# A change to a kernel

A Trainium2 kernel in Tile. Each change is traced through the code before it is run; then its result is given, and at the end why.

## The inputs

From the reference program:

~~~python
D_MODEL = 1024
BATCH = 1
SEQ = 1024
DEPTH = 2
CHUNK = 64
QBLOCK = 64
N_EVEN = (DEPTH + 1) // 2
N_ODD = DEPTH // 2
A_HEADS = 8
A_HEAD_DIM = 64
A_WIDTH = A_HEADS * A_HEAD_DIM
IDX_HEADS = 16
IDX_DIM = 64
TOPK_MAX = 256
REL_BUCKETS = 32
REL_MAX_DIST = 128
B_GROUPS = 8
B_GROUP_DIM = 64
B_WIDTH = B_GROUPS * B_GROUP_DIM
B_CHUNK = 128
C_HEADS = 8
C_KEY_DIM = 128
C_VAL_DIM = 128
C_WIDTH = C_HEADS * C_VAL_DIM
D_FF = 2816
CONV_WIDTH = 3
EPS = 1e-6
AB_SPLITS = (A_WIDTH, A_WIDTH, A_WIDTH, IDX_HEADS * IDX_DIM, IDX_DIM, IDX_HEADS, B_WIDTH, B_WIDTH)
AB_IN = sum(AB_SPLITS)
C_SPLITS = (C_HEADS * C_KEY_DIM, C_HEADS * C_KEY_DIM, C_WIDTH, C_WIDTH)
C_IN = sum(C_SPLITS)
kernel_name = 'hybrid_dsa_gmlp_hgrn2_convffn'
F32 = jnp.float32
_drawn_inputs = setup_inputs
def setup_inputs(seed: int = 0) -> dict:
    key = jax.random.key(seed)
    ks = jax.random.split(key, 19)
    def nrm(k, shape, scale):
        return jax.random.normal(k, shape, F32) * scale
    def gain(k, shape):
        return 1.0 + 0.05 * jax.random.normal(k, shape, F32)
    return {
        'x': nrm(ks[0], (BATCH, SEQ, D_MODEL), 1.0),
        'rel_bias': nrm(ks[1], (REL_BUCKETS, A_HEADS), 0.5),
        'hgrn_lb': nrm(ks[2], (DEPTH, C_HEADS * C_KEY_DIM), 0.5),
        'mix_norm': gain(ks[3], (DEPTH, D_MODEL)),
        'ffn_norm': gain(ks[4], (DEPTH, D_MODEL)),
        'final_norm': gain(ks[5], (D_MODEL,)),
        'ab_w_in': nrm(ks[6], (N_EVEN, D_MODEL, AB_IN), D_MODEL ** -0.5),
        'ab_idx_k_norm': gain(ks[7], (N_EVEN, IDX_DIM)),
        'ab_gmlp_norm': gain(ks[8], (N_EVEN, B_WIDTH)),
        'ab_w_s': nrm(ks[9], (N_EVEN, B_GROUPS, B_CHUNK, B_CHUNK), B_CHUNK ** -0.5),
        'ab_b_s': 1.0 + nrm(ks[10], (N_EVEN, B_GROUPS, B_CHUNK), 0.02),
        'ab_w_out': nrm(ks[11], (N_EVEN, A_WIDTH + B_WIDTH, D_MODEL), (A_WIDTH + B_WIDTH) ** -0.5),
        'c_w_in': nrm(ks[12], (N_ODD, D_MODEL, C_IN), D_MODEL ** -0.5),
        'c_out_norm': gain(ks[13], (N_ODD, C_VAL_DIM)),
        'c_w_out': nrm(ks[14], (N_ODD, C_WIDTH, D_MODEL), C_WIDTH ** -0.5),
        'ffn_w_up': nrm(ks[15], (DEPTH, D_MODEL, 2 * D_FF), D_MODEL ** -0.5),
        'ffn_conv_w': nrm(ks[16], (DEPTH, CONV_WIDTH, 2 * D_FF), CONV_WIDTH ** -0.5),
        'ffn_conv_b': nrm(ks[17], (DEPTH, 2 * D_FF), 0.02),
        'ffn_w_down': nrm(ks[18], (DEPTH, D_FF, D_MODEL), D_FF ** -0.5),
    }
def setup_inputs(seed=0):
    import zlib
    import numpy as np
    out = dict(_drawn_inputs(seed))
    spreads = {}
    factors = {'ab_idx_k_norm': 200.0,
     'ab_gmlp_norm': 9.03,
     'ab_b_s': 19.579,
     'ffn_conv_b': 3.02,
     'rel_bias': 4.486,
     'hgrn_lb': 6.244,
     'ffn_norm': 2.921,
     'c_out_norm': 19.363}
    for name, (base, spread) in spreads.items():
        noise = np.random.default_rng([zlib.crc32(name.encode()), seed]).standard_normal(out[name].shape)
        drawn = base * np.exp(spread * noise) if base else spread * noise
        out[name] = __import__('jax').numpy.asarray(drawn.astype(out[name].dtype))
    for name, factor in factors.items():
        out[name] = (out[name] * factor).astype(out[name].dtype)
    return out
~~~

## The kernel

This version passes the check below. Parts that the changes do not touch are left out, as marked.

~~~python
from contextlib import ExitStack
import numpy as np
import concourse.bass as bass
import concourse.tile as tile
from concourse import bass_utils, mybir
from concourse._compat import with_exitstack
FT = mybir.dt.float32
FR = mybir.dt.float32r
BF = mybir.dt.bfloat16
I32 = mybir.dt.int32
AF = mybir.ActivationFunctionType
OP = mybir.AluOpType
PSUM = bass.MemoryType.PSUM
DRAM = bass.MemoryType.DRAM
P = 128
T = 1024
H = 512
D = 1024
KT = D // P
# ... lines 20 to 25 left out
C_Q, C_K, C_V, C_IQ, C_IK, C_U, C_G = 0, 512, 1024, 1536, 2560, 2640, 3152
# ... lines 27 to 31 left out
def trunk(ctx, tc, a, out):
    nc = tc.nc
    act, dve, pool, pe = nc.scalar, nc.vector, nc.gpsimd, nc.tensor
    def pool_(name, bufs, **kw):
        return tc.tile_pool(name=name, bufs=bufs, reuse_waits="tile", **kw)
    const = ctx.enter_context(tc.tile_pool(name="const", bufs=1, reuse_waits="tile"))
    wpool = ctx.enter_context(tc.tile_pool(name="wpool", bufs=1, reuse_waits="tile"))
    dram = ctx.enter_context(tc.tile_pool(name="dram", bufs=1, space=DRAM))
    mm_ps = ctx.enter_context(tc.tile_pool(name="mm_ps", bufs=2, space=PSUM, reuse_waits="tile"))
    ident = const.tile([P, P], FT, name="ident")
    nc.sync.dma_start(ident, a["c_ident"])
    ones = const.tile([P, P], FT, name="ones")
    dve.memset(ones, 1.0)
    ones_r = const.tile([P, P], FR, name="ones_r")
    dve.tensor_copy(ones_r, ones)
    mhalf = const.tile([P, 8], FT, name="mhalf")
    dve.memset(mhalf, -0.5)
    def bank():
        return mm_ps.tile([P, H], FT, name="bank")
    def pbank():
        return mm_ps.tile([P, H], FT, name="pbank")
    def f(ap):
        return ap.bitcast(FT)
    def weights(src, place, m=1024, on_pool=True):
        raw = wpool.tile([P, 1024], FT, name="raw", bufs=2)[:, 0:m]
        nc.sync.dma_start(place(raw), src)
        hi = wpool.tile([P, 1024], FR, name="whi", bufs=4)[:, 0:m]
        lo = wpool.tile([P, 1024], FR, name="wlo", bufs=4)[:, 0:m]
# ... lines 60 to 65 left out
    def w_cols(w, c0, n=P, on_pool=True):
        src = w.rearrange("(k p) c -> p k c", p=P)[:, :, c0:c0 + n]
        hi, lo = weights(src, lambda r: r.rearrange("p (k c) -> p k c", c=n), KT * n, on_pool)
        return hi.rearrange("p (k c) -> p k c", k=KT), lo.rearrange("p (k c) -> p k c", k=KT)
    def w_wide(w, c0):
        src = w.rearrange("(k p) c -> p k c", p=P)
        r = []
        for h in range(2):
            hi, lo = weights(src[:, 4 * h:4 * h + 4, c0:c0 + 256], lambda t: t.rearrange("p (k c) -> p k c", c=256))
            hv, lv = hi.rearrange("p (k c) -> p k c", c=256), lo.rearrange("p (k c) -> p k c", c=256)
            r += [(hv[:, k], lv[:, k]) for k in range(4)]
        return r
# ... lines 78 to 89 left out
    def columns(rows, name, dma=nc.scalar):
        n = sum(r.shape[0] for r in rows)
        st = const.tile([P, P], FT, name="cst")
        at = 0
# ... lines 94 to 96 left out
        pt = bank()
        pe.transpose(pt[:, 0:n], st[0:n, :], ident[0:n, 0:n])
        c = const.tile([P, n], FT, name="col_" + name)
# ... lines 100 to 102 left out
    xd = [dram.tile([P, T], FT, name=f"xd{k}") for k in range(KT)]
# ... lines 104 to 106 left out
    def tables():
        with tc.tile_pool(name="lbp", bufs=1, reuse_waits="tile") as lp:
# ... lines 109 to 116 left out
            dve.tensor_tensor(out=sm, in0=p0[:, 0:1], in1=p0[:, 1:2], op=OP.add)
            dve.reciprocal(sm, sm)
            dve.tensor_tensor(out=p0, in0=p0, in1=sm.to_broadcast([8, 2, P]), op=OP.mult)
            dve.tensor_tensor(out=lbo[:, 0:1], in0=p0[:, 0:1], in1=p0[:, 1:2], op=OP.add)
            dve.tensor_tensor(out=lbo[:, 0:1], in0=lbo[:, 0:1], in1=p0[:, 0:1], op=OP.subtract)
            dve.tensor_scalar(out=lbo[:, 1:2], in0=lbo[:, 0:1], scalar1=-1.0, scalar2=1.0, op0=OP.mult, op1=OP.add)
            for r in range(2):
                nc.sync.dma_start(lbd[r].rearrange("(k p) -> k p", p=P), lbo[:, r])
        with tc.tile_pool(name="tb", bufs=1) as tb:
# ... lines 126 to 130 left out
            for c in range(3):
                o = bank()
# ... lines 133 to 136 left out
    def pow_rstd(r, s, scale, eng=dve):
        n = r.shape[-1]
        eng.tensor_scalar(out=r, in0=s, scalar1=scale, scalar2=EPS, op0=OP.mult, op1=OP.add)
        pool.tensor_tensor(out=r, in0=r, in1=mhalf[:, 0:n], op=OP.pow)
    def rstd(acc, scale, npool):
        s = bank()
        for i in range(4):
            pe.matmul(s[:, i * P:(i + 1) * P], acc[:, i * P:(i + 1) * P], ones, start=True, stop=True)
        r = npool.tile([P, 4], FT, name="r4")
        pow_rstd(r, s.rearrange("p (i c) -> p i c", c=P)[:, :, 0], scale)
        return r
    def on_all(r, npool):
        rh, rl = (npool.tile([P, 4], FR, name=n) for n in ("r4h", "r4l"))
        dve.tensor_copy(rh, r)
        dve.tensor_tensor(out=rl, in0=r, in1=f(rh), op=OP.subtract)
        o = bank()
        for n, v in enumerate((rh, rl)):
            dg = npool.tile([P, H], FR, name=f"dg{n}", bufs=1)
            dve.tensor_tensor(out=dg.rearrange("p (i c) -> p i c", c=P), in0=ident.unsqueeze(1).to_broadcast([P, 4, P]),
# ... lines 156 to 178 stand in the diff
        return (big.tile([P, KT, H], FR, name=f"bhi{hf}"), big.tile([P, KT, H], FR, name=f"blo{hf}"))
    def fm(o, wt, src, cols):
        for k in range(KT):
            mm3(o, (wt[0][:, k], wt[1][:, k]), (src[0][:, k, cols], src[1][:, k, cols]), k == 0, k == KT - 1)
    def tmaj(o, wt, src, i):
        h_ = src[i // 4]
        c = slice(i % 4 * P, i % 4 * P + P)
        for k in range(KT):
            mm3(o, (h_[0][:, k, c], h_[1][:, k, c]), wt[k], k == 0, k == KT - 1)
    mix0 = ctx.enter_context(ExitStack())
    h = [pair(0), pair(1)]
    with pool_("xp", 1) as xp:
        mcol = columns([a["mix_norm"].rearrange("l (k p) -> (l k) p", p=P)], "m", nc.sync)
        g_mix = (mcol[:, 0:8], mcol[:, 8:16])
        xin = []
        for i in range(8):
            xin.append(xp.tile([P, D], FT, name="xin", bufs=8))
            (nc.sync, nc.scalar)[i % 2].dma_start(xin[i], a["x"][0, i * P:(i + 1) * P, :])
        for hf in range(2):
            dg = []
            for i in range(4):
                t = xp.tile([P, D], FT, name="xs", bufs=2)
                ss = xp.tile([P, 1], FT, name="ss", bufs=4)
                act.activation(t, xin[4 * hf + i], AF.Square, accum_out=ss)
                pow_rstd(ss, ss, 1.0 / D)
                dg.append(xp.tile([P, P], FT, name="dg", bufs=8))
                dve.tensor_scalar(out=dg[i], in0=ident, scalar1=ss, scalar2=None, op0=OP.mult)
            for k in range(KT):
                pt = bank()
                for i in range(4):
                    pe.matmul(pt[:, i * P:(i + 1) * P], xin[4 * hf + i][:, k * P:(k + 1) * P], dg[i], start=True, stop=True)
                g = g_mix[0][:, k:k + 1]
# ... lines 211 to 213 left out
        for hf in range(2):
            for k in range(KT):
# ... lines 216 to 223 left out
    g_ffn, g_fin = (gcol[:, 0:8], gcol[:, 8:16]), gcol[:, 16:24]
# ... lines 225 to 232 left out
    acc = [None, None] + [tri(P * (i + 1)) for i in range(2, 8)]
# ... lines 234 to 238 left out
    with tc.tile_pool(name="idx", bufs=1, reuse_waits="tile") as ip, tc.tile_pool(name="idx2", bufs=2, reuse_waits="tile") as ip2:
# ... lines 240 to 242 left out
        wt = w_cols(w_ab, C_IK, 80, on_pool=False)
        ikw = ip.tile([80, T], FT, name="ikw")
        for hf in range(2):
            o = pbank()
            fm(o[0:80, :], wt, h[hf], slice(0, H))
            act.activation(ikw[:, halves[hf]], o[0:80, :], AF.Copy)
        tm = ip.tile([P, 8, 80], FT, name="tm")
        for g in range(2):
            o = bank()
# ... lines 252 to 257 left out
        sq = ip.tile([P, 8, 64], FT, name="sq")
        dve.tensor_tensor(out=sq, in0=tm[:, :, 0:64], in1=tm[:, :, 0:64], op=OP.mult)
        ss = ip.tile([P, 8], FT, name="ss")
        dve.tensor_reduce(out=ss, in_=sq, axis=mybir.AxisListType.X, op=OP.add)
        pow_rstd(ss, ss, 1.0 / 64)
# ... lines 263 to 266 left out
        ka = ip.tile([P, T], FR, name="ka")
        kb = ip.tile([P, T], FR, name="kb")
        for g in range(2):
            o = bank()
            for i in range(4):
                pe.transpose(o[:, i * P:(i + 1) * P], ik2[:, 4 * g + i].rearrange("p s d -> p (s d)"), ident)
            for s, (h_, l_) in enumerate(((ka, kb), (kb, ka))):
                r = slice(64 * s, 64 * s + 64)
# ... lines 275 to 277 left out
        for m in range(8):
# ... lines 279 to 282 left out
            wt = w_cols(w_ab, C_IQ + m * P)
            qs = [ip2.tile([P, 768], FR, name=f"iq{e}") for e in range(2)]
            for hf, n in ((0, 256), (1, 512)):
                o = pbank()
                fm(o[:, 0:n], wt, h[hf], slice(H - n, H))
                c = slice(0, 256) if hf == 0 else slice(256, 768)
                for e in range(2):
                    r, z = slice(64 * e, 64 * e + 64), slice(64 - 64 * e, 128 - 64 * e)
                    act.activation(qs[e][r, c], o[r, 0:n], AF.Copy)
                    dve.tensor_tensor(out=qs[e][z, c], in0=o[r, 0:n], in1=f(qs[e][r, c]), op=OP.subtract)
            for i in range(2, 8):
                n = P * (i + 1)
                for e in range(2):
# ... lines 296 to 303 left out
                    if hd == 0:
                        dve.tensor_scalar(out=acc[i], in0=rl[:, 0:n], scalar1=iw[:, i, 0:1], scalar2=None, op0=OP.mult)
                    else:
                        dve.scalar_tensor_tensor(out=acc[i], in0=rl[:, 0:n], scalar=iw[:, i, hd:hd + 1], in1=acc[i],
                                                 op0=OP.mult, op1=OP.add)
        for i in range(2, 8):
            dve.memset(acc[i][0:64, i * P + 64:(i + 1) * P], NEG)
    vp = mix0.enter_context(tc.tile_pool(name="vp", bufs=1, reuse_waits="tile"))
    qd = [dram.tile([P, T], FT, name=f"qd{m}") for m in range(4)]
    kd = [dram.tile([P, T], FT, name=f"kd{m}") for m in range(4)]
    op0 = mix0.enter_context(pool_("op0", 1))
    def operands(hd, op, raws):
        m, e = hd // 2, hd % 2
        src_q, src_k = qd[m][64 * e:64 * e + 64, :], kd[m][64 * e:64 * e + 64, :]
        hi_ = slice(64, 128)
        sq, ka = (op.tile([P, T], FR, name=f"{n}{e}") for n in ("sq", "ska"))
        kb = op.tile([P, T], FR, name=f"skb{e}")
# ... lines 321 to 323 left out
        act.activation(sq, qq, AF.Copy, scale=-0.125)
        dve.scalar_tensor_tensor(out=sq[hi_], in0=qq[hi_], scalar=-0.125, in1=f(sq[hi_]), op0=OP.mult,
# ... lines 326 to 331 left out
        return sq, ka, kb
    def bias_of(hd, op):
        bias = op.tile([P, T], FT, name=f"bias{hd % 2}")
        nc.sync.dma_start(bias, bass.AP(ts_d[hd].tensor, ts_d[hd].offset + 127, [[1152, P], [1, T]]))
        return bias
    with pool_("gm2", 2) as gp2, pool_("gm", 1) as gp, pool_("bis", 2) as bp, pool_("up", 1) as up_:
# ... lines 338 to 342 left out
        for g in range(2):
            ws = gp2.tile([P, 4, P], FT, name="ws", bufs=1)
            nc.scalar.dma_start(ws, a["ab_w_s"][0, 4 * g:4 * g + 4].rearrange("g i j -> i g j"))
            o = bank()
# ... lines 347 to 353 left out
        for dst, c0 in ((vg, C_G), (u, C_U)):
            for c in range(2):
                wt = w_wide(w_ab, c0 + 256 * c)
                for hf in range(2):
                    o = twobank().rearrange("p (i n) -> p i n", n=256)
                    for i in range(4):
                        tmaj(o[:, i], wt, h, 4 * hf + i)
                    for i in (0, 2):
# ... lines 362 to 364 left out
                        act.activation(t, o[:, i:i + 2], AF.Square, scale=GELU_A)
                        act.activation(t, t, AF.Identity, bias=ones[:, 0:1])
                        pool.tensor_tensor(out=t, in0=t, in1=z, op=OP.mult)
                        act.activation(t, t, AF.Tanh, scale=GELU_B)
                        act.activation(t, t, AF.Identity, bias=ones[:, 0:1])
                        pool.tensor_tensor(out=z, in0=t, in1=z, op=OP.mult)
            if dst is vg:
                for i in range(8):
                    t = gp2.tile([P, 512], FT, name="gs", bufs=1)
                    act.activation(t, vg[:, i], AF.Square, accum_out=ss[:, i:i + 1])
                pow_rstd(ss, ss, 0.25 / 512, pool)
# ... lines 376 to 379 left out
        def spatial(g):
            o = bank()
            ov = o.rearrange("p (n c) -> p n c", c=64)
            pe.matmul(ov, wst[:, g], vg[:, :, 64 * g:64 * g + 64], start=True, stop=True)
            t = gp2.tile([P, 8, 64], FT, name="gs", bufs=1)
            act.activation(t, ov, AF.Identity, bias=bs[:, g:g + 1])
            pool.tensor_tensor(out=u[:, :, 64 * g:64 * g + 64], in0=t, in1=u[:, :, 64 * g:64 * g + 64], op=OP.mult)
        for m in range(4):
            for c0, dd in ((C_Q, qd), (C_K, kd)):
                wt = w_cols(w_ab, c0 + m * P)
                t = gp2.tile([P, T], FT, name="qk")
                o = twobank()
                for hf in range(2):
                    fm(o[:, halves[hf]], wt, h[hf], slice(0, H))
                act.activation(t, o, AF.Copy)
                nc.sync.dma_start(dd[m], t)
                spatial(2 * m + (dd is kd))
        v_t = vp.tile([P, 8, 512], FT, name="v_t")
        for c in range(2):
            wt = w_wide(w_ab, C_V + 256 * c)
            for hf in range(2):
                o = twobank().rearrange("p (i n) -> p i n", n=256)
                for i in range(4):
                    tmaj(o[:, i], wt, h, 4 * hf + i)
                act.activation(v_t[:, 4 * hf:4 * hf + 4, 256 * c:256 * c + 256], o, AF.Copy)
        ops = operands(0, op0, lambda: gp2.tile([P, T], FT, name="qk"))
# ... lines 406 to 410 left out
        def count(i, cand):
# ... lines 412 to 414 left out
            dve.tensor_scalar(out=junk[:, 0:n], in0=acc[i], scalar1=cand, scalar2=None, op0=OP.is_ge, op1=OP.add,
# ... lines 416 to 436 left out
        for i in range(2, 8):
# ... lines 438 to 440 left out
            r = gp2.tile([P, T], FT, name="qk")
            need = bp.tile([P, 1], FT, name="need")
            dve.tensor_scalar(out=g[:, 0:n], in0=acc[i], scalar1=t_, scalar2=None, op0=OP.is_gt, op1=OP.add, accum_out=need)
            dve.tensor_scalar(out=need, in0=need, scalar1=-1.0, scalar2=float(TOPK), op0=OP.mult, op1=OP.add)
            dve.tensor_scalar(out=e[:, 0:n], in0=acc[i], scalar1=t_, scalar2=None, op0=OP.is_equal)
            dve.tensor_tensor_scan(out=r[:, 0:n], data0=ones[:, 0:1].to_broadcast([P, n]), data1=e[:, 0:n], initial=0.0, op0=OP.mult, op1=OP.add)
            dve.scalar_tensor_tensor(out=e[:, 0:n], in0=r[:, 0:n], scalar=need, in1=e[:, 0:n], op0=OP.is_le, op1=OP.mult)
            dve.scalar_tensor_tensor(out=mask[i], in0=g[:, 0:n], scalar=-1.0, in1=e[:, 0:n], op0=OP.add, op1=OP.add)
# ... lines 449 to 452 left out
        for hf in range(2):
            for c in range(4):
                o = pbank() if c % 2 else bank()
# ... lines 456 to 458 left out
    with tc.tile_pool(name="at", bufs=1, reuse_waits="tile") as ap1, tc.tile_pool(name="at2", bufs=2, reuse_waits="tile") as ap2:
# ... lines 460 to 462 left out
        def line():
            turn[0] += 1
            return f(wpool.tile([P, T], FR, name="whi" if turn[0] % 2 else "wlo", bufs=4))
        def probabilities(sq, ka, kb, bias, i):
            n = P * (i + 1)
            s = twobank()
            for c0, cn in chunks(n):
                q_ = sq[:, i * P:i * P + P]
# ... lines 471 to 477 left out
            dve.tensor_tensor_reduce(out=l[:, 0:n], in0=s[:, 0:n], in1=bias[:, 896 - i * P:896 - i * P + n],
                                     scale=1.0, scalar=-NEG, op0=OP.add, op1=OP.min, accum_out=mn)
# ... lines 480 to 484 left out
        def transposed(hd, i, l):
            n = P * (i + 1)
            all_, pts = None if hd % 2 else tri(n), []
            for g in range(0, i + 1, 4):
                o = bank()
# ... lines 490 to 495 left out
                pts.append(pt)
            return pts
        def values(m, i, pts, o):
            ts = slice(i % 4 * P, i % 4 * P + P)
# ... lines 500 to 507 left out
        with tc.manual_schedule(engines={mybir.EngineType.PE}):
            for t in range(len(steps) + 3):
                if t < len(steps):
# ... lines 511 to 515 left out
                    if ii[0] == 0 and hd < 7:
                        ops = operands(hd + 1, ap1 if hd % 2 == 0 else op0,
                                       lambda: wpool.tile([P, T], FT, name="raw", bufs=2)) + (bias_of(hd + 1, ap1),)
                if 2 <= t < len(steps) + 2:
                    hd, ii = steps[t - 2]
                    for i in ii:
                        pts[hd, i] = transposed(hd, i, ls.pop((hd, i)))
                if t >= 3 and steps[t - 3][0] % 2:
                    hd, ii = steps[t - 3]
                    for i in ii:
                        if i % 4 == 0:
                            yo = pbank()
                        values(hd // 2, i, (pts.pop((hd - 1, i)), pts.pop((hd, i))), yo)
# ... lines 529 to 531 left out
    def out_proj(hf, w, y, place, rp, stored=False, between=None):
        for m in range(KT):
            if between and m in between:
                between[m]()
            wt = w_cols(w, m * P)
            xo = rp.tile([P, H], FT, name="xo", bufs=2)
            nc.scalar.dma_start(xo, xd[m][:, halves[hf]])
            o = pbank()
            fm(o, wt, y[hf], slice(0, H))
            dve.tensor_tensor(out=xo if stored else place(m), in0=o, in1=xo, op=OP.add)
            if stored:
                nc.sync.dma_start(xd[m][:, halves[hf]], xo)
    def ffn(l, xt, h, fp, dn_ps, after, first, filler):
# ... lines 545 to 547 left out
        halo = fp.tile([P, 2 * NJ, 2], FT, name="halo", bufs=1)
        def conv(c, wt, hf):
            o = pbank() if turn[0] % 2 else bank()
            turn[0] += 1
            fm(o, wt, h[hf], slice(0, H))
            y = fp.tile([P, H], FT, name="cy", bufs=4)
            act.activation(y, o, AF.Identity, scale=cw2[:, c:c + 1], bias=cb[:, c:c + 1])
            mac = lambda d, s_, w: dve.scalar_tensor_tensor(out=d, in0=s_, scalar=w[:, c:c + 1], in1=d, op0=OP.mult,
                                                            op1=OP.add)
# ... lines 557 to 564 left out
        def up(j, hfs, gs):
            wa = w_cols(wu, j * P)
            wb = w_cols(wu, DFF + j * P)
            ya = {hf: conv(j, wa, hf) for hf in hfs}
            for hf in hfs:
                yb = conv(NJ + j, wb, hf)
                act.activation(ya[hf], ya[hf], AF.Silu)
                dve.tensor_tensor(out=yb, in0=ya[hf], in1=yb, op=OP.mult)
                hi = fp.tile([P, H], FR, name="ghi", bufs=6)
                lo = fp.tile([P, H], FR, name="glo", bufs=6)
                act.activation(hi, yb, AF.Copy)
                pool.tensor_tensor(out=lo, in0=yb, in1=f(hi), op=OP.subtract)
                gs[hf].append((hi, lo))
        def down(js, hfs, gs):
            ws = [w_row(wd, j * P) for j in js]
            for hf in hfs:
                for m in range(KT):
                    o = dn_ps.tile([P, H], FT, name="dn")
                    c = slice(m * P, m * P + P)
# ... lines 584 to 605 stand in the diff
            hn = []
            for hf in range(2):
                if hf < first:
                    for k in range(KT):
                        nc.sync.dma_start(xt[hf][:, k], xd[k][:, halves[hf]])
# ... lines 611 to 643 stand in the diff
    hpp = mix1.enter_context(tc.tile_pool(name="hpp", bufs=2, reuse_waits="tile"))
    ex_pool = mix1.enter_context(tc.tile_pool(name="ex_pool", bufs=2, space=PSUM, reuse_waits="tile"))
    lv_pool = mix1.enter_context(tc.tile_pool(name="lv_pool", bufs=2, space=PSUM, reuse_waits="tile"))
    tmat = hc.tile([P, 832], FR, name="tmat")
    aft = hc.tile([P, P], FR, name="aft")
    for dst, src in ((tmat, a["c_tmat"]), (aft, a["c_after"])):
        raw = f(hpp.tile([P, 4, 256], FR, name="ll")).rearrange("p c n -> p (c n)")[:, 0:src.shape[1]]
        nc.scalar.dma_start(raw, src)
        act.copy(dst, raw)
    lmask = hc.tile([P, 7 * 64], I32, name="lmask")
    nc.scalar.dma_start(lmask, a["c_lmask"])
    gco = hc.tile([P, 1], FT, name="gco")
    dve.tensor_scalar(out=gco, in0=g_co, scalar1=0.25, scalar2=None, op0=OP.mult)
    yd = [dram.tile([P, T], FT, name=f"yd{k}") for k in range(6)]
    state = [None] * 8
    y = []
    odd = lambda ap: ap.rearrange("p (n two) -> p n two", two=2)[:, :, 1]
    second = lambda ap, w: ap.rearrange("p (b two w) -> p b two w", two=2, w=w)[:, :, 1]
    class Group:
        def __init__(self, hf, hp):
            self.hf, self.hp = hf, hp
            self.qs, self.gs, self.kT, self.gq, self.kh, self.oS, self.sq2 = ([None, None] for _ in range(7))
            self.wt = {}
        def silu(self, c0, e, nm, bufs, o=None):
            wt = w_cols(wc, c0 + (2 * self.hp + e) * P)
            o = pbank() if o is None else o
            fm(o, wt, h[self.hf], slice(0, H))
            t = hpp.tile([P, H], FT, name=f"{nm}{e}", bufs=bufs)
            act.activation(t, o, AF.Tanh, scale=0.5)
            dve.scalar_tensor_tensor(out=t, in0=t, scalar=1.0, in1=o, op0=OP.add, op1=OP.mult)
# ... lines 674 to 676 left out
        def gate(self, e):
            early = self is groups[7]
            self.gs[e] = self.silu(3072, e, "q" if early else "gt", 2 if early else 1)
        def wide(self, c0, n, o):
            if n == 0:
                self.wt[c0] = w_wide(wc, c0 + 256 * self.hp)
            for d in range(2):
                tmaj(o[:, 256 * d:256 * d + 256], self.wt[c0], h, 4 * self.hf + 2 * n + d)
            return o.rearrange("p (c n) -> p c n", c=2)
        def forget(self, n, o=None):
            if n == 0:
                self.lb = hpp.tile([P, 2, 256], FT, name="lb", bufs=1)
                for r in range(2):
                    nc.scalar.dma_start(self.lb[:, r], lbd[r:r + 1, 256 * self.hp:256 * self.hp + 256].to_broadcast([P, 256]))
                self.k_t = hpp.tile([P, 4, 256], FT, name="k_t", bufs=1)
                self.lh, self.ll = (hpp.tile([P, 4, 256], FR, name=m) for m in ("lh", "ll"))
                self.i_t = hpp.tile([P, 4, 256], FT, name="i_t")
            bc = lambda r: self.lb[:, r:r + 1].to_broadcast([P, 2, 256])
            g, k = self.i_t[:, 2 * n:2 * n + 2], self.k_t[:, 2 * n:2 * n + 2]
            o = self.wide(1024, n, pbank()) if o is None else o.rearrange("p (c n) -> p c n", c=2)
            act.activation(g, o, AF.Sigmoid)
            dve.tensor_tensor(out=g, in0=g, in1=bc(1), op=OP.mult)
            dve.tensor_tensor(out=g, in0=g, in1=bc(0), op=OP.add)
            dve.tensor_scalar(out=k, in0=g, scalar1=-1.0, scalar2=1.0, op0=OP.mult, op1=OP.add)
        def logs(self):
            g = self.i_t
            act.activation(g, g, AF.Ln)
            act.activation(self.lh, g, AF.Copy)
            pool.tensor_tensor(out=self.ll, in0=g, in1=f(self.lh), op=OP.subtract)
        def value(self, n, o=None):
            o = self.wide(2048, n, pbank() if o is None else o)
            act.activation(self.i_t[:, 2 * n:2 * n + 2], o, AF.Copy)
        def key_turn(self, e):
            t = self.kT[e] = hw.tile([P, H], FT, name=f"kT{e}")
            o = bank()
            for c in range(4):
                pe.transpose(o[:, c * P:c * P + P], self.k_t[:, c, P * e:P * e + P], ident)
            act.copy(t, o)
            q, t = self.qs[e], hw.tile([P, 256], FT, name=f"gq{e}")
# ... lines 716 to 718 left out
        def key_end(self, n):
            o = bank()
            t = self.kh[n] = hw.tile([P, 2, 256], FT, name="kh")
            for d in range(2):
                od = o[:, 256 * d:256 * d + 256]
                pe.matmul(od, aft, self.lh[:, 2 * n + d], start=True, stop=False)
                pe.matmul(od, aft, self.ll[:, 2 * n + d], start=False, stop=True)
            act.activation(t, o.rearrange("p (c n) -> p c n", c=2), AF.Exp)
            dve.tensor_tensor(out=t, in0=t, in1=self.k_t[:, 2 * n:2 * n + 2], op=OP.mult)
        def exponents(self, c, e):
            ce = slice(P * e, P * e + P)
            ex = hw.tile([P, 7, P], FT, name="ex", bufs=NEX)
            for n, w in enumerate((H, 320)):
                ep = ex_pool.tile([P, H], FT, name="ep")
                cs = slice(H * n, H * n + w)
                pe.matmul(ep[:, 0:w], self.lh[:, c, ce], tmat[:, cs], start=True, stop=False)
                pe.matmul(ep[:, 0:w], self.ll[:, c, ce], tmat[:, cs], start=False, stop=True)
                act.activation(ex.rearrange("p l t -> p (l t)")[:, cs], ep[:, 0:w], AF.Exp)
            return self, c, e, ex
        def operands(self, c, e, ex):
            q_, k_ = self.qs[e][:, c * P:c * P + P], self.kT[e][:, c * P:c * P + P]
            kl = hw.tile([P, 6, P], FT, name="kl")
            dl = hw.tile([P, 2], FT, name="dl", bufs=4)
            for l0, nk in ((0, 4), (4, 2)):
                x = ex[:, l0:l0 + nk]
                dve.tensor_tensor(out=kl[:, l0:l0 + nk], in0=x, in1=k_.unsqueeze(1).to_broadcast([P, nk, P]), op=OP.mult)
                if l0 == 0:
                    dve.tensor_copy(dl[:, 0:1], ex[:, 0, P - 1:P])
                dve.tensor_tensor(out=x, in0=x, in1=q_.unsqueeze(1).to_broadcast([P, nk, P]), op=OP.mult)
            dve.tensor_copy(dl[:, 1:2], ex[:, 6, 63:64])
            dve.tensor_tensor(out=dl[:, 0:1], in0=dl[:, 0:1], in1=dl[:, 1:2], op=OP.mult)
# ... lines 750 to 759 stand in the diff
            t = f(hw.tile([P, H], FR, name="dg1", bufs=1))
            nc.sync.dma_start(t, yd[k][:, halves[self.hf]])
            return lambda: split(y[self.hf][0][:, k], y[self.hf][1][:, k], t)
        def spread(self, e):
            r = self.sq2[e]
            rh, rl = (hw.tile([P, 4], FR, name=n) for n in ("r4h", "r4l"))
            dve.tensor_copy(rh, r)
            dve.tensor_tensor(out=rl, in0=r, in1=f(rh), op=OP.subtract)
            self.dg = [hw.tile([P, H], FR, name=f"dg{n}", bufs=1) for n in range(2)]
            for d, v in zip(self.dg, (rh, rl)):
                dve.tensor_tensor(out=d.rearrange("p (i c) -> p i c", c=P), in0=ident.unsqueeze(1).to_broadcast([P, 4, P]),
                                  in1=f(v).unsqueeze(2).to_broadcast([P, 4, P]), op=OP.mult)
        def broadcast(self):
            self.row = bank()
            for n in range(2):
                pe.matmul(self.row, ones_r, self.dg[n], start=n == 0, stop=n == 1)
        def finish(self, e):
            hf, gs, k = self.hf, self.gs[e], 2 * self.hp + e
            dve.scalar_tensor_tensor(out=gs, in0=self.row, scalar=gco, in1=gs, op0=OP.mult, op1=OP.mult)
            dve.tensor_tensor(out=gs, in0=self.oS[e], in1=gs, op=OP.mult)
            if len(y) > hf:
                split(y[hf][0][:, k], y[hf][1][:, k], gs)
            else:
                nc.sync.dma_start(yd[k][:, halves[hf]], gs)
    def levels(G, c, e, ex, kl, dl, q_, k_):
        at = hw.tile([P, P], FT, name="at")
        for n in (1, 0):
# ... lines 787 to 789 left out
            for l in range(4 * n, 7 if n else 4):
                ls = slice((l - 4 * n) * P, (l - 4 * n) * P + P)
                if l < 6:
                    pe.matmul(lv[:, ls], kl[:, l], ex[:, l], start=True, stop=True)
                else:
                    pe.matmul(lv[:, ls][:, 0:64], k_, G.gq[e][:, 64 * c:64 * c + 64], start=True, stop=True)
            if n:
                dve.tensor_tensor(out=at, in0=lv[:, 3 * P:], in1=ident, op=OP.mult)
            for l in range(4 * n, 7 if n else 4):
                w, ls = LEVELS[l], slice((l - 4 * n) * P, (l - 4 * n) * P + P)
# ... lines 800 to 806 left out
        return G, c, e, ex, dl, at
    def output(G, c, e, ex, dl, at):
        hd, ce, cc = 2 * G.hp + e, slice(P * e, P * e + P), slice(c * P, c * P + P)
        if c == 0:
            G.oS[e] = hw.tile([P, H], FT, name=f"oS{e}")
        ok = bank()
        o, kv = ok[:, 0:P], ok[:, P:2 * P]
        last = G.hf == 1 and c == 3
        if not last:
            pe.matmul(kv, G.kh[c // 2][:, c % 2, ce], G.i_t[:, c, ce], start=True, stop=True)
        if state[hd] is not None:
            pe.matmul(o, state[hd], ex[:, 6], start=True, stop=False)
        pe.matmul(o, G.i_t[:, c, ce], at, start=state[hd] is None, stop=True)
        act.copy(G.oS[e][:, cc], o)
        if not last:
            if state[hd] is None:
                state[hd] = hc.tile([P, P], FT, name=f"st{hd}")
                dve.tensor_copy(state[hd], kv)
            else:
# ... lines 826 to 832 stand in the diff
        o = pbank()
# ... lines 834 to 839 stand in the diff
    for n in range(2):
        G.forget(n, fg[n])
    G.logs()
    for n in range(2):
        G.value(n, lv_pool.tile([P, H], FT, name="lv"))
    G.query(0, ex_pool.tile([P, H], FT, name="ep"))
    with tc.manual_schedule(engines={mybir.EngineType.PE, mybir.EngineType.DVE, mybir.EngineType.Activation}):
        G.key_turn(0)
        G.key_end(0)
        ops = [G.operands(*G.exponents(0, 0)[1:])]
        G.query(1, pbank())
        G.key_turn(1)
        ats = [levels(*ops.pop(0))]
        ops.append(G.operands(*G.exponents(0, 1)[1:]))
        for s, (G, c, e) in enumerate(steps):
            g, p = s // 8, s % 8
            N = groups[g + 1] if g < 7 else None
            L = groups[g - 1] if g else None
            back = None
            if g in (4, 5, 7) and p in (2, 3, 6, 7) and not (g == 5 and p > 3):
                back = (G if g == 7 else groups[3]).fetch((p - 2 if p < 4 else p - 4) + (4 if g == 5 else 0))
            if p == 0:
                G.key_end(1)
            if p in (4, 5) and L:
                L.broadcast()
            if p == 6 and N:
                N.key_end(0)
            if s + 2 < len(steps):
                n = steps[s + 2]
                x = n[0].exponents(*n[1:])
# ... lines 870 to 875 stand in the diff
                (N.forget, N.query, N.value, G.gate)[p // 2](p % 2)
# ... lines 877 to 887 stand in the diff
            if p < 2 and L:
# ... lines 889 to 897 stand in the diff
    G.finish(0)
    out_chunk(7)
# ... lines 900 to 905 stand in the diff
        for k in range(KT):
            sq = npool.tile([P, H], FT, name="nsq") if k else accn
# ... lines 908 to 919 stand in the diff
            nc.scalar.dma_start(g_row[0], a["final_norm"].rearrange("(o d) -> o d", o=1).to_broadcast([P, D]))
        def rest():
            for n in range(2):
                ds = slice(n * H, n * H + H)
                for i in range(4):
                    o = bank() if i % 2 and not hf else dn_ps.tile([P, H], FT, name="dn") if hf and i < 3 else pbank()
                    for k in range(4):
                        pe.transpose(o[:, k * P:(k + 1) * P], x_[:, 4 * n + k, i * P:(i + 1) * P], ident)
                    if hf and i % 2:
                        act.activation(ot[:, i, ds], o, AF.Copy, scale=r[:, i:i + 1])
                        pool.tensor_tensor(out=ot[:, i, ds], in0=ot[:, i, ds], in1=g_row[0][:, ds], op=OP.mult)
                    else:
                        dve.scalar_tensor_tensor(out=ot[:, i, ds], in0=o, scalar=r[:, i:i + 1], in1=g_row[0][:, ds],
                                                 op0=OP.mult, op1=OP.mult)
# ... lines 934 to 942 stand in the diff
_OUTS = [((1, 1024, 1024), 'float32')]
def constants():
    c = {}
    c["c_ident"] = np.eye(P, dtype=np.float32)
    diff = np.arange(1152) - 1023
    n = np.abs(diff)
    large = 8 + sum((n >= t).astype(np.int64) for t in (12, 16, 23, 32, 46, 64, 91))
    bucket = np.where(diff > 0, 16, 0) + np.where(n < 8, n, large)
    c["c_onehot"] = (np.arange(32)[:, None] == bucket[None, :]).astype(np.float32)
    c["c_bits"] = np.tile((1 << np.arange(32, dtype=np.int64)).astype(np.uint32).view(np.int32)[None], (P, 1))
    u, t = np.arange(P)[:, None], np.arange(P)[None, :]
    cols, msk = [], []
    for w in LEVELS:
        mid = t // (2 * w) * (2 * w) + w
        if w > 1:
            cols.append(np.where(t >= mid, (u >= mid) & (u <= t), (u > t) & (u < mid)))
        m = (u // (2 * w) == t // (2 * w)) & (u % (2 * w) < w)
        msk.append(m[:, np.arange(P) % (2 * w) >= w])
    cols.append((u <= t)[:, 0:64])
# ... lines 962 to 965 left out
def kernel(**inputs):
# ... lines 967 to 979 left out
    for i, (shape, dtype) in enumerate(_OUTS):
        dt = _mybir.dt.from_np(_np.dtype(dtype))
        outs.append(nc.dram_tensor(f"out_{i}_dram", shape, dt, kind="ExternalOutput").ap())
# ... lines 983 to 987 left out
~~~

## The check

Each version is built for the chip and then run in the instruction-level simulator with its race detector on. The run must end, and the outputs must be finite and agree with the reference within bounds. A version can fail by a data race, a semaphore race, a deadlock, NaN or inf, wrong values, a read of memory that it has not written, or a refusal by the build. The simulator fills memory that was never written with NaN and refuses most reads of bytes that still belong to an earlier tile. Tile gives a tile its slot at its first write; tiles of one tag take their slots in the order in which the code first writes them, while other ready work may be reordered; a deadlock over slots is found when the kernel is built. The race detector takes semaphore waits and drains, with what follows from them, as order. Queue order serves between TensorE's matmuls and transposes, except in the row-tile case below; on another engine it does not order a compute instruction's write after an earlier compute instruction's read, whatever the distance. It also counts as data races, when nothing orders them, two engines on one PSUM bank and 32-partition quadrant, reads included; two matmuls from different row tiles of one tiling mode into one bank and quadrant; and two Pool instructions in which different Q7 cores both read or both write the same 16 partitions, the cores being counted from each operand's start partition. A wait on an engine's compute instruction covers its earlier compute instructions. Most reads of SBUF or PSUM bytes last written under another tensor's name are refused, padding included.

## Change 1, to the kernel above

~~~diff
--- before.py
+++ after.py
@@ -156,23 +156,26 @@
                               in1=f(v).unsqueeze(2).to_broadcast([P, 4, P]), op=OP.mult)
             pe.matmul(o, ones_r, dg, start=n == 0, stop=n == 1)
         return o
-    def norm(xs, g, hp, npool):
+    def norm(xs, g, hp, npool, r4=None):
         hh, hl = hp
-        acc = npool.tile([P, H], FT, name="nacc")
-        for k in range(KT):
-            sq = acc if k == 0 else npool.tile([P, H], FT, name="nsq")
-            act.activation(sq, xs[k], AF.Square)
-            if k:
-                dve.tensor_tensor(out=acc, in0=acc, in1=sq, op=OP.add)
-        r4 = rstd(acc, 1.0 / D, npool)
+        r4 = [r4] if r4 is not None else []
+        if not r4:
+            acc = npool.tile([P, H], FT, name="nacc")
+            for k in range(KT):
+                sq = acc if k == 0 else npool.tile([P, H], FT, name="nsq")
+                act.activation(sq, xs[k], AF.Square)
+                if k:
+                    dve.tensor_tensor(out=acc, in0=acc, in1=sq, op=OP.add)
+        def middle():
+            r4.append(rstd(acc, 1.0 / D, npool))
         def rest():
-            r = on_all(r4, npool)
+            r = on_all(r4[0], npool)
             for k in range(KT):
                 t = npool.tile([P, H], FT, name="nt")
                 dve.scalar_tensor_tensor(out=t, in0=xs[k], scalar=g[:, k:k + 1], in1=r, op0=OP.mult, op1=OP.mult)
                 act.activation(hh[:, k], t, AF.Copy)
                 dve.tensor_tensor(out=hl[:, k], in0=t, in1=f(hh[:, k]), op=OP.subtract)
-        return rest
+        return middle, rest
     big = ctx.enter_context(tc.tile_pool(name="big", bufs=1, reuse_waits="tile"))
     halves = [slice(0, H), slice(H, T)]
     def pair(hf):
@@ -584,22 +587,24 @@
                     for n, (w_, g_) in enumerate(zip(ws, gs[hf])):
                         mm3(o, (w_[0][:, c], w_[1][:, c]), g_, n == 0, n == len(js) - 1)
                     dve.tensor_tensor(out=xt[hf][:, m], in0=xt[hf][:, m], in1=o, op=OP.add)
-        done, todo = [], [first]
+        done, todo, late = [], list(first), []
         for js, hfs in [((0, 1), (0,))] + [((j, j + 1), (0, 1)) for j in range(2, NJ, 2)] + [((0, 1), (1,))]:
             gs = {0: [], 1: []}
             for j in js:
                 up(j, hfs, gs)
-                while todo:
-                    todo.pop()()
-            down(js, hfs, gs)
+                if late:
+                    down(*late.pop())
+                elif todo:
+                    todo.pop(0)()
+            if todo:
+                late.append((js, hfs, gs))
+            else:
+                down(js, hfs, gs)
             if js[1] == NJ - 1:
-                r, rest = after(0)
+                r, *todo = after(0)
                 done.append(r)
-                todo.append(rest)
-        r, rest = after(1)
-        between = filler()
-        rest()
-        return done + [r], between
+        r, middle, rest = after(1)
+        return done + [r], filler(middle, rest)
     def out_and_ffn(l, w_out, y, after, filler, first=0):
         with pool_("xpool", 1) as xpool, pool_("np1", 2) as npool:
             xt = [xpool.tile([P, KT, H], FT, name=f"xt{hf}") for hf in range(2)]
@@ -611,33 +616,29 @@
                 else:
                     out_proj(hf, w_out, y, lambda m: xt[hf][:, m], npool, between=between if hf else None)
                 hn.append(pair(hf))
-                rests = []
-                sums = lambda hf=hf: rests.append(norm([xt[hf][:, k] for k in range(KT)], g_ffn[l], hn[hf], npool))
-                if hf < first:
-                    between = {3: sums, 5: lambda: rests.pop()()}
-                else:
-                    sums()
-                    between = {2: rests[0]}
+                parts = norm([xt[hf][:, k] for k in range(KT)], g_ffn[l], hn[hf], npool, r4_c if hf < first else None)
+                between = {4: parts[1]} if hf < first else {1: parts[0], 3: parts[1]}
             with pool_("fp", 2) as fp, pool_("dn_ps", 4, space=PSUM) as dn_ps:
-                r = ffn(l, xt, hn, fp, dn_ps, lambda hf: after(xt[hf], hf, npool, dn_ps), rests[0], filler)
+                r = ffn(l, xt, hn, fp, dn_ps, lambda hf: after(xt[hf], hf, npool, dn_ps), parts, filler)
             return r
     def next_layer(x_, hf, npool, dn_ps):
         for k in range(KT):
             nc.sync.dma_start(xd[k][:, halves[hf]], x_[:, k])
         hp = pair(hf)
         h1.append(hp)
-        return hp, norm([x_[:, k] for k in range(KT)], g_mix[1], hp, npool)
+        return hp, *norm([x_[:, k] for k in range(KT)], g_mix[1], hp, npool)
     wc = a["c_w_in"][0]
-    def forget(hf, hp):
-        wt = w_wide(wc, 1024 + 256 * hp)
+    def forget(middle, rest):
+        wt = w_wide(wc, 1024)
         r = []
         for c in range(0, 4, 2):
             r.append(pbank())
             for d in range(2):
-                tmaj(r[-1][:, 256 * d:256 * d + 256], wt, h1, 4 * hf + c + d)
+                tmaj(r[-1][:, 256 * d:256 * d + 256], wt, h1, c + d)
+            (rest if c else middle)()
         return r
     h1 = []
-    h, fg = out_and_ffn(0, a["ab_w_out"][0], y, next_layer, lambda: forget(0, 0))
+    h, fg = out_and_ffn(0, a["ab_w_out"][0], y, next_layer, forget)
     mix1 = ctx.enter_context(ExitStack())
     hw = mix1.enter_context(tc.tile_pool(name="hw", bufs=2, reuse_waits="tile"))
     hc = mix1.enter_context(tc.tile_pool(name="hc", bufs=1, reuse_waits="tile"))
@@ -750,10 +751,11 @@
             dve.tensor_scalar(out=ex[:, 6, 64:P], in0=ex[:, 0, 64:P], scalar1=dl[:, 1:2], scalar2=None, op0=OP.mult)
             dve.tensor_tensor(out=ex[:, 6, 0:64], in0=ex[:, 6, 0:64], in1=q_[:, 0:64], op=OP.mult)
             return self, c, e, ex, kl, dl[:, 0:1], q_, k_
+        def squares(self, e):
+            self.sq = f(hw.tile([P, H], FR, name="dg0", bufs=1))
+            act.activation(self.sq, self.oS[e], AF.Square)
         def sums(self, e):
-            sq = f(hw.tile([P, H], FR, name="dg0", bufs=1))
-            act.activation(sq, self.oS[e], AF.Square)
-            self.sq2[e] = rstd(sq, 0.25 / P, hw)
+            self.sq2[e] = rstd(self.sq, 0.25 / P, hw)
         def fetch(self, k):
             if len(y) == self.hf:
                 y.append(pair(self.hf))
@@ -826,7 +828,7 @@
                 dve.scalar_tensor_tensor(out=state[hd], in0=state[hd], scalar=dl, in1=kv, op0=OP.mult, op1=OP.add)
     def out_chunk(m):
         wt = w_cols(a["c_w_out"][0], m * P)
-        nm = ("ll", "k_t", "lh", "i_t", "k_t", "lh", "ll", "k_t")[m]
+        nm = ("ll", "k_t", "lh", "k_t", "k_t", "lh", "ll", "k_t")[m]
         xo = hpp.tile([P, 4, 256], FR if nm[0] == "l" else FT, name=nm, bufs=1 if nm == "k_t" else 2)
         xo = (f(xo) if nm[0] == "l" else xo).rearrange("p c n -> p (c n)")[:, 0:H]
         nc.sync.dma_start(xo, xd[m][:, halves[0]])
@@ -834,6 +836,9 @@
         fm(o, wt, y[0], slice(0, H))
         dve.tensor_tensor(out=xo, in0=o, in1=xo, op=OP.add)
         nc.sync.dma_start(xd[m][:, halves[0]], xo)
+        act.activation(sq_c if m else sums_c, xo, AF.Square)
+        if m:
+            dve.tensor_tensor(out=sums_c, in0=sums_c, in1=sq_c, op=OP.add)
     groups = [Group(hf, hp) for hf in range(2) for hp in range(4)]
     steps = [(g, c, e) for g in groups for c in range(4) for e in range(2)]
     G = groups[0]
@@ -870,6 +875,10 @@
                 ops.append(n[0].operands(*x[1:]))
             if p in (4, 5) and L:
                 L.finish(p - 4)
+            if p in (3, 4) and L:
+                L.spread(p - 3)
+            if p < 2 and L:
+                L.squares(p)
             if p == 2 and N:
                 N.logs()
             if N:
@@ -877,11 +886,12 @@
             elif p < 2:
                 G.gate(p)
             else:
+                if p == 2:
+                    spare = hpp.tile([P, 4, 256], FT, name="i_t").rearrange("p c n -> p (c n)")
+                    sums_c, sq_c = spare[:, 0:H], spare[:, H:T]
                 out_chunk(p - 2)
             if back:
                 back()
-            if p in (3, 4) and L:
-                L.spread(p - 3)
             output(*ats.pop(0))
             if ops:
                 ats.append(levels(*ops.pop(0)))
@@ -889,9 +899,10 @@
                 L.sums(p)
             if p in (3, 4) and N:
                 N.key_turn(p - 3)
-            if p == 7 and not N:
-                G.sums(0)
+        G.squares(0)
+        G.sums(0)
     out_chunk(6)
+    G.squares(1)
     G.sums(1)
     G.spread(0)
     G.broadcast()
@@ -900,6 +911,8 @@
     G.spread(1)
     G.broadcast()
     G.finish(1)
+    r4_c = const.tile([P, 4], FT, name="r4_c")
+    dve.tensor_copy(r4_c, rstd(sums_c, 1.0 / D, hw))
     mix1.close()
     def finish(x_, hf, npool, dn_ps):
         accn = npool.tile([P, H], FT, name="nacc")
@@ -908,12 +921,13 @@
             act.activation(sq, x_[:, k], AF.Square)
             if k:
                 dve.tensor_tensor(out=accn, in0=accn, in1=sq, op=OP.add)
-        s4 = bank()
-        for i in range(4):
-            c = slice(i * P, i * P + P)
-            pe.matmul(s4[:, c], accn[:, c], ones, start=True, stop=True)
         r = npool.tile([P, 4], FT, name="r4")
-        pow_rstd(r, s4.rearrange("p (i c) -> p i c", c=P)[:, :, 0], 1.0 / D)
+        def middle():
+            s4 = bank()
+            for i in range(4):
+                c = slice(i * P, i * P + P)
+                pe.matmul(s4[:, c], accn[:, c], ones, start=True, stop=True)
+            pow_rstd(r, s4.rearrange("p (i c) -> p i c", c=P)[:, :, 0], 1.0 / D)
         ot = f(big.tile([P, KT, H], FR, name=f"blo{hf}")).rearrange("p k t -> p (k t)").rearrange("p (i d) -> p i d", d=D)
         if hf == 0:
             g_row.append(npool.tile([P, D], FT, name="g_row", bufs=1))
@@ -934,9 +948,12 @@
                     t0 = hf * H + i * P
                     dst = out[0] if len(out.shape) == 3 else out
                     (nc.scalar if i % 2 else nc.sync).dma_start(dst[t0:t0 + P, ds], ot[:, i, ds])
-        return None, rest
+        return None, middle, rest
+    def last(middle, rest):
+        middle()
+        rest()
     g_row = []
-    out_and_ffn(1, a["c_w_out"][0], y, finish, lambda: None, first=1)
+    out_and_ffn(1, a["c_w_out"][0], y, finish, last, first=1)
 _INS = ['x', 'rel_bias', 'hgrn_lb', 'mix_norm', 'ffn_norm', 'final_norm', 'ab_w_in', 'ab_idx_k_norm', 'ab_gmlp_norm',
         'ab_w_s', 'ab_b_s', 'ab_w_out', 'c_w_in', 'c_out_norm', 'c_w_out', 'ffn_w_up', 'ffn_conv_w', 'ffn_conv_b',
         'ffn_w_down']
~~~

### Trace

1. The diff by hunk.
   - `norm` takes an optional `r4` and returns `(middle, rest)`. Outside `rest`, it touches tags nacc, nsq, r4 and one `bank()`.
   - `ffn` gets the lists `todo` and `late`, and `filler(middle, rest)`.
   - `out_and_ffn` gets new `between` indices and `r4_c`. `next_layer` and `forget` are adapted.
   - `sums` is split into `squares` (dg0, bufs=1) and `sums`.
   - `out_chunk` gets tag k_t for m=3, a Square into `sums_c` or `sq_c`, and a DVE add.
   - In the step loop, `L.spread(p - 3)` moves ahead of the `N`/`out_chunk` branch and ahead of `back()`. `L.squares` is added, and `spare` (tag i_t) appears at p == 2.
   - The tail gets squares/sums and `r4_c` (const, [P, 4]).
   - `finish` gets a `middle`; `last` is new.

2. `norm` and `ffn`. For l=0, `parts` of hf=0 run in hf=1's `out_proj` at m=1 and m=3, and `parts` of hf=1 become `first`. In the first trip, js=(0,1) and hfs=(0,): after j=0 `todo.pop(0)` runs middle, after j=1 it runs rest. `todo` is then empty, so `down` runs at once. Middle trips have an empty `todo`. NJ is 2816/128 = 22, so js=(20,21) does `down` and then `r, *todo = after(0)`, giving two items. The trip ((0,1),(1,)) consumes both, one per j. `late` is never filled. Are the r4 values written before rest? Yes, middle always precedes rest.

3. For l=1 with hf=0, `r4_c` is passed, `acc` stays unbound, and only `parts[1]` is called, at m=4. Middle is the only user of `acc`, and it is not called. For l=0, `hf < first` is `hf < 0`, so `r4_c` is not evaluated early. That closes.

4. `forget(middle, rest)`. `tmaj(..., h1, c + d)` runs i = 0..3, which is h1[0], written by the rest of after(0) in the last js trip. Two pbanks are held in `r`; middle and rest use `bank()` only, a different tag. h1[1] is written by rest, called at c=2 before the return. `finish` writes r in middle and reads it in rest. Nothing fails here.

5. `squares`/`sums`. At p=0, ACT writes `sq` in dg0 from `oS[0]`, and `sums(0)` reads it on PE at the end of that step. At p=1, dg0 is taken again after that read. At p=3, spread takes dg0, and broadcast at p=4 reads it. At p=4 broadcast and finish(0) precede spread(1) in code. `oS` of L is complete, since the output of its last step ran at p=7 of the previous group. The dg0 sequence is in code order throughout.

6. `spare`. For g=7, p=2 it takes an i_t slot (bufs 2). groups[7] holds one; groups[6]'s last read is its output at p=7 of g=6, so its slot is free. `out_chunk(0)` writes `sums_c` by Square; for m ≥ 1 `sq_c` is written and then added. Both are written before being read. The k_t chain m=1, 3, 4, 7 with bufs=1 follows groups[7]'s `key_end(1)` at p=0 and key_turns; each tile waits for the earlier store and Square.

7. The move of `spread`. The suspicion is tag dg1. `fetch` has `t = f(hw.tile([P, H], FR, name="dg1", bufs=1))`, filled by `nc.sync.dma_start(t, yd[k]...)`, and returns a lambda that reads t in `split(...)`. `spread` has `self.dg = [hw.tile([P, H], FR, name=f"dg{n}", bufs=1) for n in range(2)]`. Both come from the same pool under the same name, so one slot serves both.

8. When do they meet? `back` is set for g in (4, 5, 7) and p in (2, 3, 6, 7), with g=5 only at p ≤ 3. `spread` runs at p in (3, 4) with L set. Both hold at p=3 for g=4, 5 and 7. Before the change the order at p=3 was fetch, the N/out_chunk branch, `back()`, spread. After it, the order is fetch (first write of dg1 tile A), spread (first write of dg1 tile B), the branch, `back()` (last read of A).

9. Running g=7, p=3: N is None and L = groups[6]. `back = G.fetch(1)` issues the DMA that gives A the only dg1 slot. At `L.spread(0)`, DVE comes to `dve.tensor_tensor(out=d.rearrange...)` for n=1, which is B's first write. A came first in code, so B waits until A's readers, the `split` inside `back()`, have finished. The loop sits in `tc.manual_schedule(engines={PE, DVE, Activation})`, so DVE and ACT keep code order and cannot take later work first.

10. Can `split` run while DVE is held at B? Its body is in left-out lines. If any part of it that reads t is on DVE, that part stands behind B's write on the DVE queue, and the cycle closes at once. If its DVE part is empty but it has an ACT copy, the neighbours decide. `out_chunk(1)` stands between spread and `back()` in code, and now issues `act.activation(sq_c if m else sums_c, xo, AF.Square)`. That reads `xo` after `dve.tensor_tensor(out=xo, in0=o, in1=xo, op=OP.add)`, which is behind B on DVE. So ACT stops at Square, the later split copy cannot start, A is not released, and DVE stays at B. The Trainium skill's PSUM page describes ScalarE and VectorE queues as strict FIFO, which agrees with no overtaking on the chip.

11. Does another path release A? Only a `split` done wholly on Pool would avoid both queues; the printed lines that do this job (`norm`, `up`, `logs`) all take the high part by `act.activation(..., AF.Copy)`. At g=4, p=3, the branch is `N.query(1)`, with a Tanh on ACT and then a DVE operation behind B; a DVE `split` already stops there, while an ACT-plus-Pool one could slip through until g=7.

12. Remaining places. Tail: `G.squares(0)`, `G.sums(0)`, `out_chunk(6)`, `G.squares(1)` follow the dg0 order, with no fetch outstanding. `r4_c` is copied from `rstd(sums_c, 1.0 / D, hw)` after `out_chunk(7)` and before `mix1.close()`. `sums_c` sums the squares of all eight chunks of half 0, which is the quantity `norm` would form.

13. Weighing. Spaces, names and values close. What remains is the dg1 slot: with bufs=1, B's first write is placed before A's last read on engines held to code order, at p=3 of groups 4, 5 and 7. It depends on no timing, and the build looks for such slot cycles. A deadlock is forecast, with a small remainder for a Pool-only `split`.

Verdict before the run: it deadlocks (chance of passing: 8 in 100).

### Result

The version deadlocked.

~~~text
DeadlockException: Deadlock detected!
Tile whi_17402 (needed by I-17404, InstTensorScalarPtr from kernel.py::61) is waiting for a slot of tag 'whi' (without tag= or offset=, a tile's tag is its name) of pool 'wpool' (bufs=4); all of that tag's slots are held by whi_16992, whi_16998, whi_17222, whi_17304.
Tile dg1_16879 (needed by I-16881, InstTensorTensor from kernel.py::772) is waiting for a slot of tag 'dg1' (without tag= or offset=, a tile's tag is its name) of pool 'hw' (bufs=1); all of that tag's slots are held by dg1_16852.
Tile bank_16954 (needed by I-16955, InstMatmult from kernel.py::777) is waiting for a slot of tag 'bank' (without tag= or offset=, a tile's tag is its name) of pool 'mm_ps' (bufs=2); all of that tag's slots are held by bank_16918, bank_16945.
Tile raw_17634 (needed by I-17635, InstDMACopy from kernel.py::57) is waiting for a slot of tag 'raw' (without tag= or offset=, a tile's tag is its name) of pool 'wpool' (bufs=2); all of that tag's slots are held by raw_17400, raw_17406.
If the tiles on a line above must be live at the same time, raise bufs= for their tag or give some of them another tag.
  line 1000, in kernel: with _tile.TileContext(nc) as tc:
~~~

## Trying a fix

Steps 8 and 9 found it: dg1_16879 is the tile of `spread`, wanted by I-16881, a TensorTensor, and dg1_16852 that of `fetch`, holding the only slot. The whi, bank and raw lines likely queue behind. Calling `back()` before `spread` cures every meeting and keeps `spread` early.

~~~diff
--- before.py
+++ after.py
@@ -876,4 +876,6 @@
             if p in (4, 5) and L:
                 L.finish(p - 4)
+            if back:
+                back()
             if p in (3, 4) and L:
                 L.spread(p - 3)
@@ -891,6 +893,4 @@
                     sums_c, sq_c = spare[:, 0:H], spare[:, H:T]
                 out_chunk(p - 2)
-            if back:
-                back()
             output(*ats.pop(0))
             if ops:
~~~

The fetched dg1 tile now has its last read before `spread` first writes dg1, in groups 4, 5 and 7 alike, and `broadcast` reads the spread tile before the next fetch. No tile or byte is added. `back()` writes y of half 0 at g=4 and 5, when projections read h[1], and y[1] at g=7, after the last gates. The risk is a second slot or space fault in spare or r4_c that the deadlock hid. Chance of passing: 84 in 100.

The patched version passed the check.

The run confirms that releasing the fetched tile before `spread` cures the fault, and that spare and r4_c hid none; the patched version was not run on a chip. All of change 1 stays, with `spread` still ahead of the branch. Only p=3 needed the move: at p=2, 6 and 7 `back()` also goes ahead of the branch, where `spread` does not run. That the whi, bank and raw lines queue behind remains likely, not shown.

## Why change 1 failed

The rule, from the code and the message: with bufs=1, a tag's second tile cannot be written until the first is released, so on engines held to code order by `tc.manual_schedule` no read of the first tile may stand behind that write, either on the writer's queue or behind an instruction of another queue that waits for it. In the kernel before change 1, `back()` came before `spread`, which kept that order in each trip where both ran.

On a chip. The build stops while the instructions are being ordered, so no program exists and nothing reaches a chip.

The trace in hindsight. The forecast of the trace was right. Steps 8 to 10 decided it.

Step 11 is false in "all take the high part by `act.activation(..., AF.Copy)`": `on_all` and `spread` print `dve.tensor_copy(rh, r)`. It does not change the finding.

Step 11's `N.query(1)` "with a Tanh on ACT" rested on the left-out body of `query`. Steps 10 and 11 had to branch on the left-out body of `split`; the deadlock settles that it was not free of both queues. Step 9 ran g=7, but g=4 meets the same order earlier; which group the message caught is not printed.

To carry over. When a change moves a write of a bufs=1 tag inside a manually ordered loop, list every other user of that tag in the pool, and check for each trip that the earlier tile's last read still comes before the moved write in code order, or else that nothing ahead of that read on its queue waits for the write.
